# A change to a kernel

A Trainium2 kernel in Tile. Each change is traced through the code before it is run; then its result is given, and at the end why.

## The inputs

From the reference program:

~~~python
D_MODEL = 1024
BATCH = 1
SEQ = 512
DEPTH = 1
MEM_LEN = 256
POOL_WIDTH = D_MODEL // 2
POOL_WINDOWS = (2, 4, 8, 16)
POOL_GROUPS = len(POOL_WINDOWS)
POOL_GROUP_WIDTH = POOL_WIDTH // POOL_GROUPS
DIFF_HEADS = 4
DIFF_HEAD_DIM = 64
DIFF_V_DIM = 2 * DIFF_HEAD_DIM
Q_WIDTH = DIFF_HEADS * 2 * DIFF_HEAD_DIM
ATTN_WIDTH = DIFF_HEADS * DIFF_V_DIM
MIX_WIDTH = POOL_WIDTH + ATTN_WIDTH
IN_PROJ_WIDTH = POOL_WIDTH + 2 * Q_WIDTH + ATTN_WIDTH + MIX_WIDTH
Q_BLOCK = 128
ROPE_THETA = 10000.0
CROSS_HEADS = 4
CROSS_HEAD_DIM = D_MODEL // CROSS_HEADS
D_FF = 4 * D_MODEL
NORM_EPS = 1e-6
NEG_BIG = -1e30
kernel_name = "hybrid_pool_diffattn_gated_block"
_drawn_inputs = setup_inputs
def setup_inputs(seed: int = 0) -> dict:
    key = jax.random.key(seed)
    ks = jax.random.split(key, 24)
    f32 = jnp.float32
    def nrm(k, shape, scale):
        return jax.random.normal(k, shape, f32) * scale
    def gain(k, shape):
        return 1.0 + 0.02 * jax.random.normal(k, shape, f32)
    L = DEPTH
    return {
        "x": jax.random.normal(ks[0], (BATCH, SEQ, D_MODEL), f32),
        "mem": jax.random.normal(ks[1], (BATCH, MEM_LEN, D_MODEL), f32),
        "g_mix": gain(ks[2], (L, D_MODEL)),
        "w_in": nrm(ks[3], (L, D_MODEL, IN_PROJ_WIDTH), D_MODEL ** -0.5),
        "w_pool": nrm(ks[4], (L, POOL_GROUPS, POOL_GROUP_WIDTH, POOL_GROUP_WIDTH), POOL_GROUP_WIDTH ** -0.5),
        "pool_scale": gain(ks[5], (L, POOL_WIDTH)),
        "lambda_q1": nrm(ks[6], (L, DIFF_HEAD_DIM), 0.1),
        "lambda_k1": nrm(ks[7], (L, DIFF_HEAD_DIM), 0.1),
        "lambda_q2": nrm(ks[8], (L, DIFF_HEAD_DIM), 0.1),
        "lambda_k2": nrm(ks[9], (L, DIFF_HEAD_DIM), 0.1),
        "g_subln": gain(ks[10], (L, DIFF_V_DIM)),
        "w_out": nrm(ks[11], (L, MIX_WIDTH, D_MODEL), MIX_WIDTH ** -0.5),
        "g_cross": gain(ks[12], (L, D_MODEL)),
        "g_mem": gain(ks[13], (L, D_MODEL)),
        "w_cq": nrm(ks[14], (L, D_MODEL, D_MODEL), D_MODEL ** -0.5),
        "w_ckv": nrm(ks[15], (L, D_MODEL, 2 * D_MODEL), D_MODEL ** -0.5),
        "w_co": nrm(ks[16], (L, D_MODEL, D_MODEL), D_MODEL ** -0.5),
        "g_mlp": gain(ks[17], (L, D_MODEL)),
        "w_up": nrm(ks[18], (L, D_MODEL, D_FF), D_MODEL ** -0.5),
        "w_down": nrm(ks[19], (L, D_FF, D_MODEL), D_FF ** -0.5),
        "g_final": gain(ks[20], (D_MODEL,)),
    }
def setup_inputs(seed=0):
    import zlib
    import numpy as np
    out = dict(_drawn_inputs(seed))
    spreads = {}
    factors = {'g_mix': 4.334,
     'pool_scale': 8.0,
     'lambda_q1': 6.903,
     'lambda_k2': 8.0,
     'g_subln': 24.222,
     'g_cross': 8.0,
     'g_mem': 8.0,
     'g_mlp': 12.853,
     'g_final': 8.795}
    for name, (base, spread) in spreads.items():
        noise = np.random.default_rng([zlib.crc32(name.encode()), seed]).standard_normal(out[name].shape)
        drawn = base * np.exp(spread * noise) if base else spread * noise
        out[name] = jnp.asarray(drawn.astype(out[name].dtype))
    for name, factor in factors.items():
        out[name] = (out[name] * factor).astype(out[name].dtype)
    return out
~~~

## The kernel

This version passes the check below. Parts that the changes do not touch are left out, as marked.

~~~python
import heapq
import math
from contextlib import ExitStack, nullcontext
import numpy as np
import concourse.bass as bass
import concourse.tile as tile
from concourse import mybir
from concourse._compat import with_exitstack
F32 = mybir.dt.float32
F32R = mybir.dt.float32r
AF = mybir.ActivationFunctionType
ALU = mybir.AluOpType
AX = mybir.AxisListType
P = 128
T = 512
D = 1024
KC = D // P
NT = T // P
M = 256
MT = M // P
FF = 4096
NG = FF // (P * KC)
H = 4
EPS = 1e-6
LAM_INIT = 0.8 - 0.6 * math.exp(-0.3 * 0)
WINDOWS = (2, 4, 8, 16)
PAD = 16
START, SPACE, SOFTMAX, ATTEND, FINISH, POOLING = 20, 6, 15, 3, 6, 23
MEMIN, EARLY, LATE = 16, [4, 5, 6, 0, 1], [2, 7, 3]
WARM = 8
ON_POOL = (1, 3, 5, 7), (1, 3, 5)
STAT1, STATM, TURN = 16, 20, 5
RIGHT_START, RIGHT_SPACE = 12, 10
CO_ORDER = 0, 4, 1, 5, 2, 6, 3, 7
PARTS = "A11", "A12", "A21", "A22"
ORDER = "A11", "A12", "s1", "s2", "s3", "A22", "s4"
CHAIN_ORDER = "A11", "s3", "s2", "A12", "s1", "A22", "s4"
CHAIN_LIST = "A11", "s3", "s1", "s2", "A12", "A22", "s4"
FIRST_ORDER = "A11", "s1", "A12", "s2", "s3", "A22", "s4"
DOWN_ORDER = "A11", "s1", "s2", "A12", "s3", "s4", "A22"
PLAN = "k0 q0 q1 k1 q2 q3 g4 k2 g5 g6 k3 g7 u0 u1 u2 u3 g0 g1 g2 g3"
G_MIX, G_CROSS, G_MEM, G_MLP, PSCALE, GSUB, LAMS = 0, 8, 16, 24, 32, 36, 37
NG_COL = LAMS
NVEC = 4 * 64
COS, SIN, MASK, RCNT = 0, 512, 1024, 1536
NCST = RCNT + 4 * PAD
@with_exitstack
def block_kernel(ctx: ExitStack, tc: tile.TileContext, x0g, xT, memT, wv, wm, wst, wcq, wdn, wckv, wpool, vecs, csts, idn, gfin, out):
    nc = tc.nc
    ctx.enter_context(tc.manual_schedule(engines={mybir.EngineType.PE}))
    pool = ctx.enter_context(tc.tile_pool(name="sb", bufs=1))
    first, early = ExitStack(), ExitStack()
    stage = first.enter_context(tc.tile_pool(name="stage", bufs=1))
    apool = early.enter_context(tc.tile_pool(name="early", bufs=1))
    mid, late = {}, {}
    psum = ctx.enter_context(tc.tile_pool(name="ps", bufs=1, space=bass.MemoryType.PSUM))
# ... lines 57 to 63 left out
    def nm(s):
        uid[0] += 1
        return f"{s}_{uid[0]}"
    EARLY_TAGS = ("at", "gate", "padu", "pad", "cst")
    STAGE_TAGS = ("tmp", "ss", "rstd", "rrow", "rscr", "ssm", "mrstd")
    LATE_TAGS = ("tmp", "mraw", "mhl", "sums", "few", "raws")
    MID_TAGS = ("mfac", "mraw")
    def sb(tag, shape, bufs, dt=F32):
        if tag in MID_TAGS and not late:
            return mid["pool"].tile(shape, dt, tag=tag, name=nm(tag), bufs=bufs)
        if tag in STAGE_TAGS and not late:
            return stage.tile(shape, dt, tag=tag, name=nm(tag), bufs=bufs)
        p = apool if tag in EARLY_TAGS else late["pool"] if tag in LATE_TAGS else pool
        return p.tile(shape, dt, tag=tag, name=nm(tag), bufs=bufs)
    def tmp(dt=F32):
        return sb("tmp", [P, T], 3 if late else 10, dt)
    def small(n=1):
        return sb("small", [P, 4], 24)[:, :n]
    def pair(tag, bufs):
        return sb(tag, [P, 2, T], bufs, F32R)
    def ps(tag, bufs):
        return psum.tile([P, T], F32, tag=tag, name=nm(tag), bufs=bufs)
    def acc():
        return ps("acc", 2)
    def f(ap):
        return ap.bitcast(F32)
    V = nc.vector
    G = nc.gpsimd
    WPOOL = ()
    ROPE_E, MERGE_E, MLO_E, ZLO_E = G, G, G, G
    S = nc.scalar
    def mm3(o, lh, ll, rh, rl, start, stop, free=False):
        nc.tensor.matmul(o, lh, rh, start=start, stop=False, skip_group_check=free)
        nc.tensor.matmul(o, lh, rl, start=False, stop=False, skip_group_check=free)
        nc.tensor.matmul(o, ll, rh, start=False, stop=stop, skip_group_check=free)
    def split(hi, lo, src, eng=V):
        S.copy(hi, src)
        eng.tensor_tensor(lo, src, f(hi), op=ALU.subtract)
    home = sb("vx", [P, 608], 1)
    vx = home[:, :NG_COL + T]
    vec = vx[:, :NG_COL]
    cst = sb("cst", [P, NCST], 1)
    FIRST = NG_COL + M
# ... lines 107 to 123 left out
    def add(src):
        blocks.append(src)
        return len(blocks) - 1
    raw, ready, made = {}, {}, set()
    def fetch(key, src, tag, bufs):
        if key not in raw:
            raw[key] = sb(tag, [P, D], bufs)
            nc.sync.dma_start(raw[key], src)
        return raw[key]
    def part(key, name):
        n = PARTS.index(name)
        if key[0] == "dn":
            return wdn[KC * key[1] + 2 * n + key[3]]
        return (wcq if key[0] == "cq" else wst)[4 * key[1] + n]
    def sibling(key, name):
        return key[:2] + (name,) + key[3:]
    def load(i):
# ... lines 141 to 143 left out
        if isinstance(key, tuple):
            name, n = key[2], 3 if key[0] == "cq" else 5
            if name in ("s1", "s3"):
                first, then = ("A22", "A21") if name == "s1" else ("A21", "A11")
                if key not in raw:
                    r = fetch(key, part(key, first), "mraw", n)
# ... lines 150 to 161 left out
    def combined(key):
        if key[2] in ("s2", "s4"):
            r = raw[sibling(key, "s1")]
            if key[0] != "dn" or key[2] == "s2":
                V.tensor_tensor(r, r, raw[sibling(key, "A11" if key[2] == "s2" else "A12")], op=ALU.add)
            return r
        return raw[key]
    def prep(i):
        if i >= len(blocks) or i in made:
            return
        made.add(i)
        load(i)
        r = combined(blocks[i]) if isinstance(blocks[i], tuple) else raw[i]
        if i >= FIRST_UP and (i - FIRST_UP + 4) % 5 > 2:
            hi = sb("mhl", [P, D], 4, F32R)
            lo = sb("mhl", [P, D], 4, F32R)
        else:
            hi = sb("whi", [P, D], 3, F32R)
            lo = sb("wlo", [P, D], 3, F32R)
        if i == 0:
            V.tensor_copy(hi[:, :T], r[:, :T])
            V.tensor_tensor(lo[:, :T], r[:, :T], f(hi[:, :T]), op=ALU.subtract)
            split(hi[:, T:], lo[:, T:], r[:, T:])
        elif i == 1:
            for c in (slice(T), slice(T, D)):
                split(hi[:, c], lo[:, c], r[:, c])
        else:
            split(hi, lo, r, G if i in WPOOL else V)
        if isinstance(blocks[i], tuple) and blocks[i][0] == "dn" and blocks[i][2] == "s2":
            nc.gpsimd.dma_start(r, part(blocks[i], "A12"), accum_op=ALU.add)
        ready[i] = (hi, lo)
    def weights(i):
        far = 4 if i >= FIRST_UP else 0
        for j in range(i, i + 4 + far):
            if j < FIRST_CQ or (mid if j < FIRST_UP else late):
                load(j)
        for j in range(i, i + 3 + far // 4):
            if j < FIRST_CQ or (mid if j < FIRST_UP else late):
                prep(j)
        return ready.pop(i)
    def rsqrt(dst, ssum, scale, v, l, by=None):
        V.tensor_scalar(v, ssum, scale, EPS, op0=ALU.mult, op1=ALU.add)
        S.activation(l, ssum, AF.Ln, bias=eps, scale=scale)
        S.activation(dst, l, AF.Exp, scale=-0.5)
        S.activation(l, dst, AF.Square)
        V.scalar_tensor_tensor(l, l, -0.5, v, op0=ALU.mult, op1=ALU.mult)
        if by is not None:
            by(dst)
        V.scalar_tensor_tensor(dst, l, 1.5, dst, op0=ALU.add, op1=ALU.mult)
    def split_sq(sq, w, eng=V):
        hi = tmp(F32R)[:, :w]
        lo = tmp(F32R)[:, :w]
        split(hi, lo, sq, eng)
        return hi, lo
    def bcast_sum(o, hi, lo):
        nc.tensor.matmul(o, ones, hi, start=True, stop=False)
        nc.tensor.matmul(o, ones, lo, start=False, stop=True)
    def rstd_full(sp, scratch, w=T):
        o = ps("tr", 2)[:, :w]
        bcast_sum(o, *sp)
        r = sb("rstd", [P, w], 1) if w == T else sb("mrstd", [P, w], 1)[:, :w]
        rsqrt(r, o, 1.0 / D, scratch, tmp()[:, :w])
        return r
    def rstd_rows(sp, n):
        hi, lo = sp
        o = ps("tr", 2)
        for i in range(n):
            c = slice(i * P, (i + 1) * P)
            nc.tensor.matmul(o[:, 2 * i:2 * i + 2], hi[:, c], ones[:, :2], start=True, stop=False)
            nc.tensor.matmul(o[:, 2 * i:2 * i + 2], lo[:, c], ones[:, :2], start=False, stop=True)
        r = sb("rrow", [P, 16], 2)[:, :2 * n]
        rsqrt(r, o[:, :2 * n], 1.0 / D, sb("rscr", [P, 8], 4)[:, :2 * n], sb("rscr", [P, 8], 4)[:, :2 * n])
        return r
    def accumulate(ss, k, src, w=T):
        if k == 0:
            S.activation(ss, src, AF.Square)
        else:
            sq = tmp()[:, :w]
            S.activation(sq, src, AF.Square)
            V.tensor_tensor(ss, ss, sq, op=ALU.add)
    def scaled(hi, lo, src, g):
        S.activation(hi, src, AF.Copy, scale=g)
        V.scalar_tensor_tensor(lo, src, g, f(hi), op0=ALU.mult, op1=ALU.subtract)
    clock = [0]
    due = []
    def after(steps, fn, *args):
        heapq.heappush(due, (clock[0] + steps, uid[0], fn, args))
        uid[0] += 1
    def run_due():
        while due and due[0][0] <= clock[0]:
            _, _, fn, args = heapq.heappop(due)
            fn(*args)
    def tick(n=1):
        for _ in range(n):
            clock[0] += 1
            run_due()
    def flush():
        while due:
            clock[0] = max(clock[0], due[0][0])
            run_due()
    def tile_mm(o, w, rhs, ks=range(KC), first=True, last=True):
        ks = list(ks)
        for n, k in enumerate(ks):
            c = slice(k * P, (k + 1) * P)
            mm3(o, w[0][:, c], w[1][:, c], rhs[k][0], rhs[k][1],
                first and n == 0, last and n == len(ks) - 1)
            tick()
    WU, WQ, WK, WGATE, WOUT, WCO = 0, 4, 8, 12, 20, 28
    base = {"u": WU, "q": WQ, "k": WK, "g": WGATE}
    plan = [(e[0], int(e[1])) for e in
            PLAN.split()]
    where = {}
    for k in range(4):
        where["v", k] = add(wv[k])
    for kind, m in plan:
        where[kind, m] = add(wm[base[kind] + m])
    for m in range(KC):
        where["out", m] = add(wm[WOUT + m])
    for m in range(KC):
        where["mk", m] = add(wckv[m])
    for half in range(2):
        for k in range(4):
            where["mv", half, k] = add(wckv[KC + 4 * half + k])
    FIRST_CQ = len(blocks)
    for n in range(2):
        for name in ORDER:
            where["cq", n, name] = add(("cq", n, name))
    for m in CO_ORDER:
        where["co", m] = add(wm[WCO + m])
    FIRST_UP = len(blocks)
    for g in range(NG):
        for n in (2 * g, 2 * g + 1):
            for name in CHAIN_LIST if n > 1 else ORDER if n else FIRST_ORDER:
                where["up", n, name] = add(("up", n, name))
        for name in DOWN_ORDER:
            for b in range(2):
                where["dn", g, name, b] = add(("dn", g, name, b))
    def W(*key):
        return weights(where[key])
    xr = {0: vx[:, NG_COL:]}
    xg = {}
    ss = sb("ss", [P, T], 1)
    st = {}
    def load_x(k):
        xr[k] = tmp()
        nc.sync.dma_start(xr[k], xT[:, k, :])
    def x_in(k):
        pr = pair("xg", 8)
        for c in (slice(M), slice(M, T)) if k == 0 else (slice(T),):
            scaled(pr[:, 0, c], pr[:, 1, c], xr[k][:, c], vec[:, G_MIX + k:G_MIX + k + 1])
        xg[k] = (pr[:, 0, :], pr[:, 1, :])
    load(0)
    x_in(0)
    prep(0)
    x_in(1)
    load_x(2)
# ... lines 318 to 324 left out
    def lambdas():
# ... lines 326 to 334 left out
        V.tensor_tensor(lam[:, 2:3], lam[:, 0:1], lam[:, 1:2], op=ALU.subtract)
        V.tensor_scalar(lam[:, 3:4], lam[:, 2:3], LAM_INIT, None, op0=ALU.add)
        V.tensor_scalar(gsub, vec[:, GSUB:GSUB + 1], 1.0 - LAM_INIT, None, op0=ALU.mult)
        st["lam"], st["gsub"] = lam[:, 3:4], gsub
    def v_proj():
        o = [ps("sc", 3), ps("sc", 3), ps("sc", 3), ps("av", 1)]
        tbs = [slice(i * P, (i + 1) * P) for i in range(NT)]
        for b in range(4):
            wh, wl = W("v", b)
            for kk in range(2):
                k = 2 * b + kk
                if k not in xg:
                    x_in(k)
                c = slice(kk * T, (kk + 1) * T)
                for some in (range(2), range(2, NT)) if k == 0 else (range(NT),):
                    for i in some:
                        nc.tensor.matmul(o[i], xg[k][0][:, tbs[i]], wh[:, c], start=k == 0, stop=False)
                    for i in some:
                        nc.tensor.matmul(o[i], xg[k][1][:, tbs[i]], wh[:, c], start=False, stop=False)
                    for i in some:
                        nc.tensor.matmul(o[i], xg[k][0][:, tbs[i]], wl[:, c], start=False, stop=k == KC - 1)
                accumulate(ss, k, xr[k])
        sp = split_sq(ss, T)
# ... lines 358 to 372 left out
    def qk_proj(which, h):
# ... lines 374 to 378 left out
        V.tensor_tensor(a, o, cos_r, op=ALU.mult)
        ROPE_E.tensor_tensor(b, b, sin_r, op=ALU.mult)
        nc.gpsimd.tensor_tensor(a, a, b, op=ALU.add)
        s = pair("s", 6)
        top, bot = slice(0, 64), slice(64, 128)
        S.copy(s[top, 0, :], a[top, :])
        V.tensor_tensor(s[bot, 0, :], a[top, :], f(s[top, 0, :]), op=ALU.subtract)
# ... lines 386 to 393 left out
    def scores(h, i):
        q, k, z = st["q", h], st["k", h], st["z", h]
        n = P * (i + 1)
        tb = slice(i * P, (i + 1) * P)
        es, sm = [], small(2)
        for c in range(2):
            o = ps("sc", 3)
            nc.tensor.matmul(o[:, :n], q[:, c, tb], k[:, c, :n], start=True, stop=False)
            nc.tensor.matmul(o[:, :n], q[:, c, tb], z[:, c, :n], start=False, stop=True)
            e, mn = tmp(), small()
            with tc.high_priority():
                V.tensor_tensor_reduce(e[:, :n], o[:, :n], mask[:, T - n:], -0.125, 3.0e38,
                                       ALU.add, ALU.min, mn)
                S.activation(e[:, :n], e[:, :n], AF.Exp, bias=mn, scale=-1.0, accum_out=sm[:, c:c + 1])
            es.append(e)
        V.reciprocal(sm, sm)
        V.tensor_tensor(sm[:, 1:2], sm[:, 1:2], st["lam"], op=ALU.mult)
        S.activation(es[1][:, :n], es[1][:, :n], AF.Copy, scale=sm[:, 1:2])
        V.scalar_tensor_tensor(es[0][:, :n], es[0][:, :n], sm[:, 0:1], es[1][:, :n],
                               op0=ALU.mult, op1=ALU.subtract)
        after(SOFTMAX, flip, h, i, es[0])
    def flip(h, i, a):
        if i == 0:
            st["at", h] = (sb("at", [P, NT, T], 2, F32R), sb("at", [P, NT, T], 2, F32R))
        at = st["at", h]
        n = P * (i + 1)
        tr = ps("tr", 2)
        for b in range(i + 1):
            nc.tensor.transpose(tr[:, b * P:(b + 1) * P], a[:, b * P:(b + 1) * P], ident)
        src = tr[:, :n].rearrange("p (b t) -> p b t", t=P)
        split(at[0][:, :i + 1, i * P:(i + 1) * P], at[1][:, :i + 1, i * P:(i + 1) * P], src)
        if i == NT - 1:
            after(ATTEND, attend, h)
    def attend(h):
        at = st["at", h]
        o = ps("av", 1)
        e = slice(h * P, (h + 1) * P)
        for b in range(NT):
            vh, vl = st["v"][b]
# ... lines 433 to 437 left out
        def finish():
            s = ps("tr", 2)
            bcast_sum(s, *sp)
            y = tmp()
            rsqrt(y, s, 1.0 / P, sq, tmp(),
                  lambda r: V.scalar_tensor_tensor(r, o, st["gsub"], r, op0=ALU.mult, op1=ALU.mult))
            merge(4 + h, y)
        after(FINISH, finish)
    gate, mixed, pooled = {}, {}, {}
    def gate_proj(m):
# ... lines 448 to 452 left out
        S.activation(t, g, AF.Abs)
        S.activation(t, t, AF.Exp, scale=-1.0)
        S.activation(t, t, AF.Ln, bias=one_f[:, 0:1])
        V.scalar_tensor_tensor(g, g, 0.0, t, op0=ALU.min, op1=ALU.subtract)
# ... lines 457 to 460 left out
    def merge(m, y):
        eng = MERGE_E if m < 4 else V
        eng.tensor_tensor(y, y, gate.pop(m), op=ALU.mult)
        pr = pair("mix", 8)
        split(pr[:, 0, :], pr[:, 1, :], y, MLO_E if m < 4 else V)
        mixed[m] = (pr[:, 0, :], pr[:, 1, :])
    def pool_weights():
        r = sb("wraw", [P, D], 3)[:, :T]
        nc.sync.dma_start(r, wpool)
        p = pair("s", 6)
        split(p[:, 0, :], p[:, 1, :], r)
        st["wp"] = p
# ... lines 473 to 494 left out
    def pool_mix(g, sp):
        y = ps("tr", 2)
        c = slice(g * P, (g + 1) * P)
        mm3(y, st["wp"][:, 0, c], st["wp"][:, 1, c], sp[0], sp[1], True, True)
        if g % 2 == 0:
            st["pooled"] = sb("s", [P, 2, T], 6)
        t = st["pooled"][:, g % 2, :]
        S.activation(t, y, AF.Copy, scale=vec[:, PSCALE + g:PSCALE + g + 1])
        pooled[g] = t
        if g in gate:
            merge(g, t)
# ... lines 506 to 513 left out
    def residual(m, o):
        t = res[m]
        V.tensor_tensor(t, o, t, op=ALU.add)
    def projection(key, rhs, early, late, done, between=None, order=range(KC)):
        held = []
        for m in order[:3]:
            w = W(key, m)
            o = ps("sc", 3)
            tile_mm(o, w, rhs, early, True, False)
            held.append((o, w))
        if between:
            between()
        for m, (o, w) in zip(order, held):
            tile_mm(o, w, rhs, late, False, True)
            done(m, o)
        for m in order[3:]:
# ... lines 530 to 532 left out
    def mem_in():
        mg = {}
        sm = sb("ssm", [P, M], 1)
        for k2 in range(KC // 2):
            t = st["mem"][k2 // 2][:, k2 % 2 * T:(k2 % 2 + 1) * T]
            pr = pair("s", 6)
            for kk in range(2):
                k = 2 * k2 + kk
                c = slice(kk * M, (kk + 1) * M)
                scaled(pr[:, 0, c], pr[:, 1, c], t[:, c], vec[:, G_MEM + k:G_MEM + k + 1])
                accumulate(sm, k, t[:, c], M)
# ... lines 544 to 546 left out
        def stats():
            st["mrstd"] = rstd_full(sp, sm, M)
            st["mrow"] = rstd_rows(sp, MT)
        after(STATM, stats)
    def mem_k(m):
        o = acc()[:, :M]
        tile_mm(o, W("mk", m), st["mg"])
        t = tmp()[:, :M]
        V.tensor_tensor(t, o, st["mrstd"], op=ALU.mult)
        if m % 2 == 0:
            st["mkp"] = pair("mix", 8)
        p, c = st["mkp"], slice((m % 2) * M, (m % 2 + 1) * M)
        split(p[:, 0, c], p[:, 1, c], t)
        st["mk", m] = (p[:, 0, c], p[:, 1, c])
    def mem_v(half):
        o = [acc(), acc()] if half else [ps("sc", 3), ps("sc", 3)]
        for b in range(4):
            wh, wl = W("mv", half, b)
            for kk in range(2):
                k = 2 * b + kk
                c = slice(kk * T, (kk + 1) * T)
                for i in range(MT):
                    tb = slice(i * P, (i + 1) * P)
                    mm3(o[i], st["mg"][k][0][:, tb], st["mg"][k][1][:, tb], wh[:, c], wl[:, c],
                        k == 0, k == KC - 1)
                    tick()
# ... lines 573 to 576 left out
    A, B = slice(0, M), slice(M, T)
    class Right(dict):
        def __init__(self, col, tag, bufs, tag2, bufs2):
            super().__init__((n, {}) for n in ("B11", "T1", "B21", "B22", "T2", "T3", "T4"))
            self.col, self.pair, self.pair2 = col, (tag, bufs), (tag2, bufs2)
            self.kept, self.both, self.half, self.rest = {}, {}, None, []
        def parts(self, name, k, pr, c):
            self[name][k] = (pr[:, 0, c], pr[:, 1, c])
        def gain(self, m):
            return vec[:, self.col + m:self.col + m + 1]
        def add(self, m):
            k, t, g = m % 4, res[m], self.gain(m)
# ... lines 589 to 595 left out
            if m < 4:
                S.activation(x, t, AF.Copy, scale=g)
                V.tensor_tensor(x[:, B], x[:, A], x[:, B], op=ALU.subtract)
                self.kept[k] = x[:, B]
# ... lines 600 to 602 left out
                return
            S.activation(x, t, AF.Copy, scale=g)
            b12 = (self.both[k][:, 0, :] if late else tmp())[:, :M]
            S.activation(b12, res[k][:, B], AF.Copy, scale=self.gain(k))
            y = self.both[k][:, 1, :] if late else tmp()
            V.scalar_tensor_tensor(y[:, A], x[:, B], -1.0, self.kept[k], op0=ALU.mult, op1=ALU.subtract)
# ... lines 609 to 619 left out
        def finish(self, k, x, y, pr):
            split(pr[:, 0, :], pr[:, 1, :], x)
            V.scalar_tensor_tensor(y[:, A], y[:, A], -1.0, x[:, A], op0=ALU.mult, op1=ALU.subtract)
            if k % 2 == 0:
                self.half = pair(*self.pair2)
            c = slice(k % 2 * M, k % 2 * M + M)
            split(self.half[:, 0, c], self.half[:, 1, c], y[:, A])
            self.parts("T4", k, self.half, c)
        def last(self):
            for r in self.rest:
                self.finish(*r)
    ss1 = sb("ss", [P, T], 1)
    rcross = Right(G_CROSS, "xg", 8, "mfac", 6)
    def done_out(m, o):
        residual(m, o)
        accumulate(ss1, m, res[m])
    middle = ExitStack()
    def settle():
        flush()
        sb("edge", [P, 48], 1)
        early.close()
        mid["pool"] = middle.enter_context(tc.tile_pool(name="mid", bufs=1))
        for m in range(KC):
            res[m] = sb("vr", [P, T], 8)
            nc.sync.dma_start(res[m], xT[:, m, :])
        st["mem"] = [sb("mraw", [P, D], 3) for _ in range(2)]
        for j, t in enumerate(st["mem"]):
            nc.sync.dma_start(t, memT[:, 4 * j:4 * j + 4, :])
        after(MEMIN, mem_in)
    projection("out", mixed, EARLY, LATE, done_out, settle)
    sp1 = split_sq(ss1, T)
    def stats1():
        r = rstd_rows(sp1, NT)
        st["r1"] = [r[:, 2 * i:2 * i + 1] for i in range(NT)]
        V.tensor_scalar(r, r, 1.0 / 16.0, None, op0=ALU.mult)
    after(STAT1, stats1)
    cross_o = {}
    def cross_scores(h, tag, bufs):
        es = []
        for j in range(NT // 2):
            o = ps(tag, bufs)
            for b in range(2):
                i = 2 * j + b
                tb = slice(i * P, (i + 1) * P)
                for c in range(2):
                    q, k = st["cq", 2 * h + c], st["mk", 2 * h + c]
# ... lines 666 to 669 left out
            for b in range(2):
                c, r = slice(b * M, (b + 1) * M), st["r1"][2 * j + b]
                V.tensor_tensor(mx[:, b:b + 1], mx[:, b:b + 1], r, op=ALU.mult)
                S.activation(e[:, c], o[:, c], AF.Exp, bias=mx[:, b:b + 1], scale=r, accum_out=sm[:, b:b + 1])
            V.reciprocal(sm, sm)
            for b in range(2):
                c = slice(b * M, (b + 1) * M)
                V.tensor_scalar(e[:, c], e[:, c], sm[:, b:b + 1], None, op0=ALU.mult)
            es.append(e)
        st["p", h] = es
    def cross_transpose(h):
        pt = pair("mfac", 6), pair("mfac", 6)
        for j, e in enumerate(st["p", h]):
            tr = ps("tr", 2)
            for c in range(MT):
                for b in range(2):
                    nc.tensor.transpose(tr[:, (2 * c + b) * P:(2 * c + b + 1) * P],
                                        e[:, b * M + c * P:b * M + (c + 1) * P], ident)
            src = tr.rearrange("p (c t) -> p c t", c=MT)
            split(pt[0][:, :, j * M:(j + 1) * M], pt[1][:, :, j * M:(j + 1) * M], src)
        st["pt", h] = pt
    def cross_out(h):
        pt = st["pt", h]
        for dc in range(2):
            o = ps("av", 1) if (h, dc) in ((0, 0), (3, 1)) else acc()
            m = 2 * h + dc
            c = slice((m % 4) * P, (m % 4) * P + P)
            for i in range(MT):
                vh, vl = st["mv", m // 4, i]
                mm3(o, vh[:, c], vl[:, c], pt[0][:, i, :], pt[1][:, i, :], i == 0, i == MT - 1)
            pr = pair("xg", 8)
            split(pr[:, 0, :], pr[:, 1, :], o)
            cross_o[m] = (pr[:, 0, :], pr[:, 1, :])
    for m in range(KC):
        after(RIGHT_START + RIGHT_SPACE * m, rcross.add, m)
    after(RIGHT_START + RIGHT_SPACE * KC, rcross.last)
    for m in range(KC):
        mem_k(m)
    mem_v(0)
    mem_v(1)
    def seven(key, n, order, factors, finish, bank={}, homes={}):
        u, five = dict(homes), None
        def plus(new, o, old):
            if new not in u:
                u[new] = tmp()
            V.tensor_tensor(u[new], o, u[old], op=ALU.add)
        for name in order:
            o = bank.get(name) or ps("sc", 3)
            block_product(W(key, n, name), factors[RIGHT[name]], o)
            if name == "A11":
                if "P1" not in u:
                    u["P1"] = tmp()
                S.copy(u["P1"], o)
            elif name == "s2":
                plus("U2", o, "P1")
            elif name == "s1":
                five = o
            elif name == "s3":
                plus("U3", o, "U2")
                plus("C22", five, "U3")
                u.setdefault("U4", u["U2"])
                plus("U4", five, "U2")
                finish("22", u["C22"], -1.0)
            elif name == "A12":
                plus("C11", o, "P1")
                finish("11", u["C11"], 1.0)
            elif name == "A22":
                u.setdefault("C21", u["U3"])
                plus("C21", o, "U3")
                finish("21", u["C21"], -1.0)
            elif name == "s4":
                u.setdefault("C12", u["U4"])
                plus("C12", o, "U4")
                finish("12", u["C12"], 1.0)
    own = []
    def two(t):
        return t.rearrange("p (j t) -> p j t", j=2)
    RIGHT = {"A11": "B11", "s2": "T2", "s1": "T1", "s3": "T3", "A12": "B21", "A22": "T4", "s4": "B22"}
    def block_product(w, rhs, o, onto=False):
        for i in range(2):
            for k in range(4):
                e = slice((4 * i + k) * P, (4 * i + k + 1) * P)
                mm3(o[:, i * M:(i + 1) * M], w[0][:, e], w[1][:, e], *rhs[k],
                    not onto and i == 0 and k == 0, i == 1 and k == 3, True)
                if k % 2:
                    tick()
    def quads(tag, bufs, store, j0):
        x, y = ((pair(tag, bufs), pair(tag, bufs)) for _ in range(2))
        for i in range(2):
            store(j0 + i, (x[0][:, i, :], x[1][:, i, :]))
            store(j0 + 2 + i, (y[0][:, i, :], y[1][:, i, :]))
        return {c: (q[0][:, :, h], q[1][:, :, h])
                for c, q, h in (("11", x, A), ("12", x, B), ("21", y, A), ("22", y, B))}
    def cross_query(n):
        def store(m, p):
            st["cq", m] = p
        q = quads("s", 6, store, 4 * n)
        def finish(c, t, sign):
            hi, lo = q[c]
            t = two(t)
            if sign > 0:
                split(hi, lo, t)
            else:
                S.activation(hi, t, AF.Copy, scale=sign)
                V.scalar_tensor_tensor(lo, t, sign, f(hi), op0=ALU.mult, op1=ALU.subtract)
        seven("cq", n, ORDER, rcross, finish)
    cross_query(0)
    after(2, cross_scores, 1, "acc", 2)
    after(7, cross_scores, 0, "acc", 2)
    after(23, cross_transpose, 1)
    after(26, cross_transpose, 0)
    cross_query(1)
    flush()
    cross_scores(3, "sc", 3)
    cross_out(1)
    cross_scores(2, "sc", 3)
    cross_transpose(3)
    cross_out(0)
    cross_out(3)
    after(2, cross_transpose, 2)
    after(7, cross_out, 2)
    right = Right(G_MLP, "mix", 8, "s", 6)
    def done_co(m, o):
        with tc.high_priority() if m in CO_ORDER[-2:] else nullcontext():
            residual(m, o)
            right.add(m)
        if m == KC - 1:
            right.last()
    def renew():
        flush()
        middle.close()
        first.close()
        late["pool"] = ctx.enter_context(tc.tile_pool(name="late", bufs=1))
    projection("co", cross_o, [0, 1, 2, 3, 6, 7], [4, 5], done_co, renew, CO_ORDER)
    sums = sb("sums", [P, 32], 1)
    rows = {}
    def square_sum(t, i, col):
        S.activation(tmp(), rows[t, i], AF.Square, accum_out=sums[:, col:col + 1])
    def turn(i, t):
        o = ps("tr", 2) if t % 2 else acc()
        for j in range(4):
            nc.tensor.transpose(o[:, j * P:(j + 1) * P], res[4 * i + j][:, t * P:(t + 1) * P], ident)
        rows[t, i] = sb("vr", [P, T], 8)
        S.copy(rows[t, i], o)
        square_sum(t, i, NT * i + t)
        if i and t == NT - 1:
            v = sums[:, :NT]
            V.tensor_tensor(v, v, sums[:, NT:2 * NT], op=ALU.add)
            V.tensor_scalar(v, v, 1.0 / D, EPS, op0=ALU.mult, op1=ALU.add)
            V.reciprocal(sums[:, 2 * NT:3 * NT], v)
            V.tensor_scalar(sums[:, 6 * NT:7 * NT], sums[:, 2 * NT:3 * NT], -1.0, None, op0=ALU.mult)
    for i in range(2):
        for t in range(NT):
            after(TURN + (NT + 1) * i + t, turn, i, t)
    def gather(t, i, o, c=slice(T), minus=False):
        y, o, n = rows[t, i][:, c], o[:, c], (6 if minus else 2) * NT + t
        V.scalar_tensor_tensor(y, o, sums[:, n:n + 1], y, op0=ALU.mult, op1=ALU.add)
    gf = []
    few = {}
    def begin_norm(t, c):
        few[t] = sb("few", [P, 8], 4)
        V.tensor_scalar(few[t][:, 0:1], c, 1.0 / D, EPS, op0=ALU.mult, op1=ALU.add)
    def norm(t, c, by):
        x, v, l, r = (few[t][:, j:j + 1] for j in range(4))
        V.scalar_tensor_tensor(v, c, by, x, op0=ALU.mult, op1=ALU.add)
        S.activation(l, v, AF.Ln)
        S.activation(r, l, AF.Exp, scale=-0.5)
    def refine(t):
        _, v, l, r = (few[t][:, j:j + 1] for j in range(4))
        V.tensor_tensor(l, r, r, op=ALU.mult)
        V.scalar_tensor_tensor(l, l, -0.5, v, op0=ALU.mult, op1=ALU.mult)
        V.scalar_tensor_tensor(r, l, 1.5, r, op0=ALU.add, op1=ALU.mult)
    def scale(t, i, y, eng, queue=nc.sync):
        r = few[t][:, 3:4]
        if eng is S:
            S.activation(y, y, AF.Copy, scale=r)
        else:
            V.tensor_scalar(y, y, r, None, op0=ALU.mult)
        queue.dma_start(out[t * P:(t + 1) * P, i * T:(i + 1) * T], y)
    def chained(key, n, factors, finish, u, seven):
        x, y, w = ps("sc", 3), own[n % 2], ps("sc", 3)
        for name in CHAIN_ORDER:
            o = x if name in ("A11", "A12") else w if name in ("s3", "A22") else y
            block_product(W(key, n, name), factors[RIGHT[name]], o, name in ("s2", "A12", "s1", "A22", "s4"))
            if name == "A11":
                S.copy(y, x)
            elif name == "s3":
                S.copy(seven, w)
            elif name == "s2":
                S.copy(u, y)
            elif name == "A12":
                finish("11", x, 1.0)
            elif name == "s1":
                V.tensor_tensor(seven, y, seven, op=ALU.add)
                finish("22", seven, -1.0)
            elif name == "A22":
                V.tensor_tensor(u, w, u, op=ALU.add)
                finish("21", u, -1.0)
            elif name == "s4":
                finish("12", y, 1.0)
    def up_set(n, done):
        one, both = sb("raws", [P, 2, T], 4), sb("raws", [P, 2, T], 4)
        home = {"11": one[:, 0, :], "21": one[:, 1, :], "12": both[:, 0, :], "22": both[:, 1, :]}
        def finish(c, t, sign):
            S.activation(home[c], t, AF.Relu, scale=sign)
            S.activation(home[c], home[c], AF.Square)
            if c == "21":
                done("1", one)
            elif c == "12":
                done("2", both)
        if n > 1:
            chained("up", n, right, finish, home["21"], home["22"])
            return
        if n:
            own.extend(acc() for _ in range(2))
        u = {"P1": home["12"], "U2": home["12"], "U3": home["21"], "U4": home["12"], "C11": home["11"],
             "C21": home["21"], "C22": home["22"], "C12": home["12"]}
        seven("up", n, ORDER if n else FIRST_ORDER, right, finish,
              {"A11": own[1], "s2": own[0]} if n else {}, u)
    def flat(t):
        return t.rearrange("p a t -> p (a t)")
    def factor(fac, name, t):
        hi, lo = (flat(pair("xg", 8)) for _ in range(2))
        split(hi, lo, flat(t))
        fac[name] = hi, lo
    def down_part(o, f, t, b, wt, first, h=slice(0, T)):
        for kk in range(2):
            e = slice(kk * T + h.start, kk * T + h.stop)
            c = slice((2 * b + kk) * M + t * P, (2 * b + kk) * M + (t + 1) * P)
            mm3(o[:, h], f[0][:, c], f[1][:, c], wt[0][:, e], wt[1][:, e], first and b + kk == 0, b + kk == 2, True)
        if h.start == 0:
            tick()
    ADDS = {"s1": ("22",), "s2": ("12",), "A12": ("11",), "s3": ("22",), "s4": ("12",), "A22": ("21",)}
    def early_step(t, i):
        c = 3 * NT + 2 * t + i
        square_sum(t, i, c)
        begin_norm(t, sums[:, c:c + 1])
        V.tensor_tensor(rows[t, i], rows[t, i], gf[0][:, i * T:(i + 1) * T], op=ALU.mult)
    def col(n):
        return sums[:, n:n + 1]
    def onto(t, o, o2=None):
        v = col(NT + t)
        for c, to in ((slice(T), o),) if o2 is None else ((A, o), (B, o2)):
            V.scalar_tensor_tensor(to[:, c], rows[t, 1][:, c], v, o[:, c], op0=ALU.mult, op1=ALU.add)
    def finale(fac, z, apart):
        q = sums[:, 2 * NT:3 * NT]
        V.tensor_scalar(sums[:, NT:2 * NT], sums[:, :NT], -1.0, None, op0=ALU.mult)
        V.scalar_tensor_tensor(sums[:, 7 * NT:], q, 1.0 / D, q, op0=ALU.mult, op1=ALU.mult)
        onto(0, own[0])
        onto(1, own[1], apart)
        f4, fl = fac[RIGHT["s4"]], fac[RIGHT["A22"]]
        junk = sb("mraw", [P, D], 5)
        g0, g1 = gf[0][:, :T], gf[0][:, T:]
        byd = 1.0 / D
        def squares(src, c, n):
            S.activation(junk[:, c], src, AF.Square, accum_out=col(n))
        def product(z_, name, f, t, o, ws, cs):
            for b in range(2):
                if len(ws) == b:
                    ws.append(W("dn", NG - 1, name, b))
            for c in cs:
                for b in range(2):
                    down_part(o, f, t, b, ws[b], z_, c)
        w4, wl, full = [], [], slice(0, T)
        product(False, "s4", f4, 0, z[0], w4, (full,))
        product(False, "s4", f4, 1, z[1], w4, (full,))
        product(False, "A22", fl, 0, own[0], wl, (full,))
        product(False, "A22", fl, 1, own[1], wl, (A,))
        product(False, "A22", fl, 1, apart, wl, (B,))
        ends = {}
        for t in (2, 3):
            n = 3 * NT + 2 * t
            gather(t, 0, z[t - 2])
            squares(rows[t, 0], full, n)
            if t == 3:
                scale(2, 0, ends[2], V)
            ends[t] = tmp()
            V.tensor_tensor(ends[t], rows[t, 0], g0, op=ALU.mult)
            norm(t, col(n), byd)
            refine(t)
            if t == 2:
                scale(2, 1, rows[2, 1], S)
        n, s2 = 3 * NT + 1, [col(7 * NT + t) for t in range(2)]
        squares(own[0], full, n)
        scale(3, 1, rows[3, 1], S)
        V.scalar_tensor_tensor(rows[0, 1], own[0], col(6 * NT), g1, op0=ALU.mult, op1=ALU.mult)
        norm(0, col(n), s2[0])
        scale(3, 0, ends[3], V)
        y, n = rows[1, 1], 5 * NT
        squares(own[1][:, A], A, n)
        V.scalar_tensor_tensor(y[:, A], own[1][:, A], col(6 * NT + 1), g1[:, A], op0=ALU.mult, op1=ALU.mult)
        refine(0)
        V.scalar_tensor_tensor(few[1][:, 0:1], col(n), s2[1], few[1][:, 0:1], op0=ALU.mult, op1=ALU.add)
        o = apart[:, B]
        scale(0, 1, rows[0, 1], V)
        squares(o, B, n + 1)
        norm(1, col(n + 1), s2[1])
        V.scalar_tensor_tensor(y[:, B], o, col(6 * NT + 1), g1[:, B], op0=ALU.mult, op1=ALU.mult)
        scale(0, 0, rows[0, 0], S)
        refine(1)
        scale(1, 1, y, V)
        scale(1, 0, rows[1, 0], S, nc.scalar)
    def down(g, fac, raws):
        last = g == NG - 1
        x, z = ([ps(tag, n) for _ in range(2)] for tag, n in (("tr", 2), ("sc", 3)))
        bank = {"A11": x, "s1": z, "s2": own, "A12": x, "s3": own, "s4": z, "A22": own}
        for name in DOWN_ORDER:
            if last and name == "s4":
                apart = ps("tr", 2)
                finale(fac, z, apart)
                return
            o, ws = bank[name], []
            for b, t in ((0, 0), (0, 1), (1, 0), (1, 1)):
                if len(ws) == b:
                    ws.append(W("dn", g, name, b))
                down_part(o[t], fac[RIGHT[name]], t, b, ws[b], name in ("A11", "s1"))
            if last and name == "s3":
                e = mybir.EngineType
                ctx.enter_context(tc.manual_schedule(engines={e.PE, e.DVE, e.Activation}))
            for t in range(2):
                if name == "A11":
                    S.copy(own[t], x[t])
                for c in ADDS.get(name, ()):
                    row, i = 2 * (c[1] == "2") + t, int(c[0]) - 1
                    gather(row, i, o[t], minus=i == 1)
                    if last and name in ("A12", "s3"):
                        early_step(row, i)
            if name == "A11":
                V.tensor_tensor(raws["12"], raws["22"], raws["12"], op=ALU.subtract)
                factor(fac, "T3", raws["12"])
            elif name == "s1":
                factor(fac, "B22", raws["22"])
            elif name == "s2":
                V.scalar_tensor_tensor(raws["12"], raws["11"], -1.0, raws["21"], op0=ALU.mult, op1=ALU.subtract)
                factor(fac, "T4", raws["12"])
    for g in range(NG):
        fac, raws = {}, {}
        def even(c, t):
            raws["1" + c] = t
            if c == "1":
                factor(fac, "B11", t)
            else:
                V.tensor_tensor(raws["11"], raws["11"], t, op=ALU.subtract)
                factor(fac, "T1", raws["11"])
        def odd(c, t):
            raws["2" + c] = t
            if c == "1":
                factor(fac, "B21", t)
            else:
                with tc.high_priority():
                    V.scalar_tensor_tensor(raws["11"], t, -1.0, raws["11"], op0=ALU.mult, op1=ALU.subtract)
                    factor(fac, "T2", raws["11"])
        up_set(2 * g, even)
        up_set(2 * g + 1, odd)
        if g == NG - 1:
            gf.append(flat(sb("mix", [P, 2, T], 8)))
            nc.sync.dma_start(gf[0], gfin)
        down(g, fac, raws)
    flush()
def _mtiles(w):
    k, n = w.shape
    return w.reshape(k // P, P, n // P, P).transpose(2, 1, 0, 3).reshape(n // P, P, k)
def _ntiles(w):
    k, n = w.shape
    return (w.reshape(k // (2 * P), 2, P, n // T, T).transpose(3, 0, 2, 1, 4)
            .reshape(-1, P, 2 * T))
def _constants():
    c = np.zeros((P, NCST), np.float32)
    e = -np.arange(0, 64, 2, dtype=np.float32) / np.float32(64)
    inv = (10000.0 ** e.astype(np.float64)).astype(np.float32)
    ang = np.arange(T, dtype=np.float32)[:, None] * inv[None, :]
    cos, sin = np.cos(ang).T, np.sin(ang).T
    for j in range(4):
        c[32 * j:32 * j + 32, COS:COS + T] = cos
        c[32 * j:32 * j + 32, SIN:SIN + T] = sin if j % 2 else -sin
    q, k = np.arange(P)[:, None], np.arange(P)[None, :]
    c[:, MASK + T - P:MASK + T] = np.where(k > q, np.float32(-1e30), np.float32(0))
    for g, w in enumerate(WINDOWS):
        cnt = np.minimum(np.arange(PAD) + 1, w).astype(np.float32)
        c[:, RCNT + PAD * g:RCNT + PAD * (g + 1)] = np.float32(1) / cnt
    return c
def _layout(i):
    w_in = i["w_in"][0]
    col = lambda a: a.reshape(-1, P).T
    wm = np.concatenate(
        [_mtiles(w_in[:, :1536]), _mtiles(w_in[:, 2048:]), _mtiles(i["w_out"][0]),
         _mtiles(i["w_co"][0])])
    wst = (i["w_up"][0].reshape(2, 4, P, NG, 2, 2, 2, P).transpose(3, 4, 5, 0, 2, 6, 1, 7)
           .reshape(NG * 8, P, D))
    wcq = (i["w_cq"][0].reshape(2, 4, P, 2, 2, 2, P).transpose(3, 4, 0, 2, 5, 1, 6)
           .reshape(8, P, D))
    wdn = (i["w_down"][0].reshape(NG, 4, 2, P, 2, T).transpose(0, 4, 1, 3, 2, 5)
           .reshape(NG * KC, P, D))
    wckv = np.concatenate([_mtiles(i["w_ckv"][0][:, :D]), _ntiles(i["w_ckv"][0][:, D:])])
    lams = np.concatenate([i[n][0] for n in ("lambda_q1", "lambda_k1", "lambda_q2", "lambda_k2")])
    xT = i["x"][0].reshape(T, KC, P).transpose(2, 1, 0)
    gains = [col(i[n]) for n in ("g_mix", "g_cross", "g_mem", "g_mlp", "pool_scale", "g_subln")]
    return {
        "x0g": np.concatenate(gains + [xT[:, 0, :]], axis=1),
        "xT": xT,
        "memT": i["mem"][0].reshape(M, KC, P).transpose(2, 1, 0),
        "wv": _ntiles(w_in[:, 1536:2048]),
        "wm": wm,
        "wst": wst,
        "wcq": wcq,
        "wdn": wdn,
        "wckv": wckv,
        "wpool": i["w_pool"][0].transpose(1, 0, 2).reshape(P, T),
        "vecs": np.broadcast_to(lams, (P, NVEC)),
        "csts": _constants(),
        "idn": np.eye(P, dtype=np.float32),
        "gfin": np.broadcast_to(i["g_final"], (P, D)),
    }
def kernel(**inputs):
    import concourse.bacc as bacc
    from concourse.bass_utils import run_bass_kernel_spmd
    arrays = {n: np.ascontiguousarray(a) for n, a in
              _layout({k: np.asarray(v) for k, v in inputs.items()}).items()}
    nc = bacc.Bacc("TRN2", target_bir_lowering=False, num_devices=1)
    args = [nc.dram_tensor(n, a.shape, mybir.dt.from_np(a.dtype), kind="ExternalInput").ap()
            for n, a in arrays.items()]
    args.append(nc.dram_tensor("out", (T, D), F32, kind="ExternalOutput").ap())
    with tile.TileContext(nc, schedule_with_timeline_sim=True) as tc:
        block_kernel(tc, *args)
    r = run_bass_kernel_spmd(nc, [arrays], core_ids=[0])
    return np.ascontiguousarray(r.results[0]["out"].reshape(1, T, D))
~~~

## The check

Each version is built for the chip and then run in the instruction-level simulator with its race detector on. The run must end, and the outputs must be finite and agree with the reference within bounds. A version can fail by a data race, a semaphore race, a deadlock, NaN or inf, wrong values, a read of memory that it has not written, or a refusal by the build. The simulator fills memory that was never written with NaN and refuses most reads of bytes that still belong to an earlier tile. Tile gives a tile its slot at its first write; tiles of one tag take their slots in the order in which the code first writes them, while other ready work may be reordered; a deadlock over slots is found when the kernel is built.

## Change 1, to the kernel above

~~~diff
--- before.py
+++ after.py
@@ -900,23 +900,20 @@
         if h.start == 0:
             tick()
     ADDS = {"s1": ("22",), "s2": ("12",), "A12": ("11",), "s3": ("22",), "s4": ("12",), "A22": ("21",)}
-    def early_step(t, i):
+    def early_step(t, i, eng):
         c = 3 * NT + 2 * t + i
         square_sum(t, i, c)
         begin_norm(t, sums[:, c:c + 1])
-        V.tensor_tensor(rows[t, i], rows[t, i], gf[0][:, i * T:(i + 1) * T], op=ALU.mult)
+        eng.tensor_tensor(rows[t, i], rows[t, i], gf[0][:, i * T:(i + 1) * T], op=ALU.mult)
     def col(n):
         return sums[:, n:n + 1]
-    def onto(t, o, o2=None):
-        v = col(NT + t)
-        for c, to in ((slice(T), o),) if o2 is None else ((A, o), (B, o2)):
-            V.scalar_tensor_tensor(to[:, c], rows[t, 1][:, c], v, o[:, c], op0=ALU.mult, op1=ALU.add)
+    def onto(t, c, o, to):
+        V.scalar_tensor_tensor(to[:, c], rows[t, 1][:, c], col(NT + t), o[:, c], op0=ALU.mult, op1=ALU.add)
     def finale(fac, z, apart):
         q = sums[:, 2 * NT:3 * NT]
         V.tensor_scalar(sums[:, NT:2 * NT], sums[:, :NT], -1.0, None, op0=ALU.mult)
         V.scalar_tensor_tensor(sums[:, 7 * NT:], q, 1.0 / D, q, op0=ALU.mult, op1=ALU.mult)
-        onto(0, own[0])
-        onto(1, own[1], apart)
+        onto(0, slice(T), own[0], own[0])
         f4, fl = fac[RIGHT["s4"]], fac[RIGHT["A22"]]
         junk = sb("mraw", [P, D], 5)
         g0, g1 = gf[0][:, :T], gf[0][:, T:]
@@ -941,14 +938,14 @@
             n = 3 * NT + 2 * t
             gather(t, 0, z[t - 2])
             squares(rows[t, 0], full, n)
-            if t == 3:
-                scale(2, 0, ends[2], V)
             ends[t] = tmp()
             V.tensor_tensor(ends[t], rows[t, 0], g0, op=ALU.mult)
             norm(t, col(n), byd)
+            onto(1, B if t == 3 else A, own[1], apart if t == 3 else own[1])
             refine(t)
             if t == 2:
                 scale(2, 1, rows[2, 1], S)
+                scale(2, 0, ends[2], S)
         n, s2 = 3 * NT + 1, [col(7 * NT + t) for t in range(2)]
         squares(own[0], full, n)
         scale(3, 1, rows[3, 1], S)
@@ -984,6 +981,7 @@
                     ws.append(W("dn", g, name, b))
                 down_part(o[t], fac[RIGHT[name]], t, b, ws[b], name in ("A11", "s1"))
             if last and name == "s3":
+                prep(where["dn", g, "A22", 1])
                 e = mybir.EngineType
                 ctx.enter_context(tc.manual_schedule(engines={e.PE, e.DVE, e.Activation}))
             for t in range(2):
@@ -993,7 +991,7 @@
                     row, i = 2 * (c[1] == "2") + t, int(c[0]) - 1
                     gather(row, i, o[t], minus=i == 1)
                     if last and name in ("A12", "s3"):
-                        early_step(row, i)
+                        early_step(row, i, G if i else V)
             if name == "A11":
                 V.tensor_tensor(raws["12"], raws["22"], raws["12"], op=ALU.subtract)
                 factor(fac, "T3", raws["12"])
~~~

### Trace

1. The hunks, in order.
- Hunk 1a: `early_step` gains `eng`. The multiply of `rows[t, i]` by `gf[0]` runs on the passed engine.
- Hunk 1b: `onto` becomes `onto(t, c, o, to)`, one column range per call. It touches `own`, `apart`, `rows[t, 1]` and `sums`.
- Hunk 1c: the finale keeps `onto(0, slice(T), own[0], own[0])` before the products. The call for row block 1 goes.
- Hunk 2: `scale(2, 0, ends[2], V)` goes from the t == 3 trip. `scale(2, 0, ends[2], S)` is added at the end of the t == 2 trip. `onto(1, B if t == 3 else A, own[1], apart if t == 3 else own[1])` is added in both trips.
- Hunk 3: `prep(where["dn", g, "A22", 1])` is added before the manual schedule of DVE and Activation begins.
- Hunk 4: `early_step(row, i, G if i else V)`.

2. Is GpSimd legal for the multiply? `early_step` runs on the last g for "A12" (`ADDS` "11": rows 0 and 1, i = 0, so V) and "s3" ("22": rows 2 and 3, i = 1, so G). The operands are `rows[2, 1]`, `rows[3, 1]` and `gf[0][:, 512:1024]`. Each is an F32 tile of `sb(...)` in SBUF, shape [128, 512]. No PSUM operand reaches G. The square of the same row is traced before the multiply, and `scale(2, 1, ...)` and `scale(3, 1, ...)` are traced after it, so dependencies on the row tile order all three. Legal and ordered.

3. Does the early prep take blocks out of order? The last `g` covers 28 blocks from `FIRST_UP` + 84. The down part has offsets 98 to 111: s3 is 106 and 107, s4 is 108 and 109, A22 is 110 and 111. `W` on 107 has `far = 4`, so it preps 107 to 110 and loads up to 114, cut at the end by `load` (its guard lines are left out). The added prep is 111, the next in order, and its raw data is already requested. Offset 111 gives (111 + 4) % 5 = 0, so it uses `whi`/`wlo`. Users of that tag before it are 106 (0), 107 (1) and 108 (2); 109 and 110 give 3 and 4 and use `mhl`. With three slots, 111 follows 106, whose matmuls are traced before the prep. Nothing it waits for stands behind it. `made` keeps the later `weights` call from repeating the work. No slot cycle here.

4. `scale(2, 0, ends[2], S)`: `ends[2]` is written by the V multiply, and `few[2][:, 3:4]` by `norm(2)` and `refine(2)`. All are traced earlier in the same trip. The ACT copy with a per-partition scale is legal, and the DMA follows it. `tmp` now has three slots, and `ends[2]` and `ends[3]` hold two. That closes.

5. Are the `sums` columns ready for the moved `onto`? It reads `col(NT + 1)`, column 5, written by `V.tensor_scalar(sums[:, NT:2 * NT], ...)` at the head of `finale`. Column 5 is still unchanged at both new calls. `rows[1, 1]` is overwritten only later, by `y[:, A]` and `y[:, B]` after the loop. Both values are available.

6. Now the order of `onto(1, ...)` against the products. The product lines lie between the hunks and are unchanged:
`product(False, "A22", fl, 1, own[1], wl, (A,))`
`product(False, "A22", fl, 1, apart, wl, (B,))`
Before the change, `onto(1, own[1], apart)` ran first. It put rows·v + own into `own[1][:, A]` and `apart[:, B]`, and the matmuls added to those seeds.
Half A after the change: PE adds the A22 product to `own[1][:, 0:256]`. Then, on trip t = 2, DVE computes rows·v + `own[1][:, A]` in place. Addition commutes, so the sum is the same up to rounding.
Half A survives the move.

7. Half B after the change, by hand. The product goes b = 0: kk = 0, 1, then b = 1: kk = 0, 1. Each `down_part` with h = slice(256, 512) makes six matmuls into `apart[:, 256:512]`, 12 in all, with `first` False. On trip t = 3 comes `onto(1, B, own[1], apart)`, that is
`V.scalar_tensor_tensor(apart[:, B], rows[1, 1][:, B], col(NT + 1), own[1][:, B], ...)`.
Its inputs are `rows[1, 1]`, column 5 and `own[1][:, B]`. `apart[:, B]` is only the output. So the full A22 product for half B, held in `apart`, is overwritten. `own[1][:, B]` never got that product, because the preceding line covers only A.

8. Could some later line restore it? `o = apart[:, B]` is next read by `squares(o, B, n + 1)` and by the write of `y[:, B]`. No product follows the loop. Could the schedule run the matmuls after the DVE write? PE and DVE are both manually ordered, and a write after a write on one tile is tracked in traced order. The matmuls come first on every schedule.

9. What do the matmuls add onto? `apart = ps("tr", 2)` takes a slot last held by a bank of `x`, whose A11 matmuls set the written bits over 512 columns. As the Trainium skill's PSUM page puts it, a matmul without `first_mm` adds wherever the bit is set, and ScalarE or VectorE accesses do not change bits. Formerly DVE wrote the B columns first, so the addend was the seed. Now the first access to the new tile is an accumulating matmul, and its addend is the earlier tile's finite contents. Does this poison the result? The DVE write of step 7 replaces all 256 columns on all partitions before any reader, so the stale value does not reach the output. The remaining question is whether the simulator counts the adder's fetch as a read of another tile's bytes. The printed lines do not settle it. `skip_group_check` is True for these calls.

10. Size of the error. Rows 128 to 255, output columns 768 to 1023, lose the last group's A22·T4 product. T4 is built from squared ReLU halves of order one, and the w_down block contributes a normal share of the row. Both the elements and the sum of squares in `squares(o, B, n + 1)` change. The latter moves the RMS of all 128 rows. This is far above rounding, and the values stay finite.

11. Bank conflicts: `onto` on `apart` and `own[1]` against PE are ordered by tile dependencies per bank. `apart` and `own[1]` are different banks. No race appears.

12. Weighing. The certain fault on every schedule is the discarded A22 product in `apart[:, B]`, which should show as wrong values in one output block. The stale-accumulate of step 9 happens earlier and would be met first if the simulator refuses it as a read. That is the rival forecast. The GpSimd multiply, the prep and the moved scale raise no fault. Wrong values are the likelier report.

Verdict before the run: it gives wrong values (chance of passing: 3 in 100).

### Result

The version read memory that it had not written, or went out of bounds.

~~~text
RuntimeError: Attempt to read data for psum tensor tr_1291_6999 (id: 207) accessed memory that's potentially conflicting with
  - tr_1246_6769 (line 85, id: 203)
~~~

## Trying a fix

Steps 7 and 9 found it: `tr_1291_6999` (id 207) is most likely `apart`, and `tr_1246_6769` (line 85, id 203) the earlier tile of its slot, whose bytes the first accumulating matmul fetches. The repair must seed `apart[:, B]` before its product, which also cures step 7's overwrite.

~~~diff
--- before.py
+++ after.py
@@ -915,4 +915,5 @@
         V.scalar_tensor_tensor(sums[:, 7 * NT:], q, 1.0 / D, q, op0=ALU.mult, op1=ALU.mult)
         onto(0, slice(T), own[0], own[0])
+        onto(1, B, own[1], apart)
         f4, fl = fac[RIGHT["s4"]], fac[RIGHT["A22"]]
         junk = sb("mraw", [P, D], 5)
@@ -942,5 +943,6 @@
             V.tensor_tensor(ends[t], rows[t, 0], g0, op=ALU.mult)
             norm(t, col(n), byd)
-            onto(1, B if t == 3 else A, own[1], apart if t == 3 else own[1])
+            if t == 2:
+                onto(1, A, own[1], own[1])
             refine(t)
             if t == 2:
~~~

DVE now writes all of `apart[:, B]` before PE adds the A22 product, as in the passing kernel, and nothing overwrites the sum. Half A keeps its late, in-place seed in `own[1]`, whose bytes are already its own; `rows[1, 1]` and column 5 are unchanged there. No tile is added. What remains is a hidden fault in the early `prep`, the GpSimd multiply or the moved `scale`; steps 2 to 4 argue against each. Chance of passing: 88 in 100.

The patched version passed the check.

The run confirms that seeding `apart[:, B]` before its product clears the refusal and gives values within bounds; the patched version was not run on a chip. The patch cures the fault. It gives up the later place of the half B `onto`, which again stands before the products; half A stays in the loop. The GpSimd multiply, the `prep` and the moved `scale` passed with it, but none was tested alone. The word "must" in the try was too strong: by the code, the half B product could instead go into `own[1][:, B]`, which already belongs to that tile, with the late `onto` then writing the whole sum to `apart[:, B]` (not run). The access reported is the one of step 9; step 7 found the separate loss of the product. Half A's late `onto` is an add after its product, not a seed.

## Why change 1 failed

The rule is the Trainium skill's PSUM page: a matmul without `first_mm` adds wherever the written bit is set. All 12 matmuls of `product(False, "A22", fl, 1, apart, wl, (B,))` have `start` False, so the first needs a seed. Before the change `onto(1, own[1], apart)` supplied it.

On a chip the stale addend alone would vanish, because the later `onto` overwrites those columns. The same overwrite discards the A22 product, so the code shows wrong values on a chip as well (not run).

The trace in hindsight. Step 9 found the access that the run reports, then left it open: "The printed lines do not settle it." The stated check settles most of it: the simulator refuses most reads of bytes that still belong to an earlier tile, and the message shows that it counts such an add as a read. The step's remarks on `skip_group_check` and on the later overwrite do not bear on that fetch: the run refused it with both in place.

Step 12 then chose the lost product although it called the stale add the one met first. The add precedes the overwrite on every schedule, by the same ordering that step 8 used. The second fault, the discarded product of step 7, follows from the code but was not reached by the run. The patched version does not have it.

Step 10 called the squared ReLU halves "of order one" without adding anything up, and that is false: `setup_inputs` multiplies `g_mlp` by 12.853, `right` scales the residual by that gain, and the row's norm is applied only later through `sums`, so the squares are far above one. That the lost product is far above rounding stands as reasoning from the code; its size was not measured by the run. The block numbers 106 to 111 and the three slots of step 3 recount correctly.

To carry over. When a matmul with `start` False may become the first access to a newly taken PSUM tile, look at the written bits of its columns. Where they are set, it adds to leftover bytes unless something writes those columns first, and that add is to be reported ahead of any later loss of its result. Where they are clear, it overwrites, and a seed other than zero is lost. Here the A11 matmuls of the slot's earlier tile had set them.
